# A change to a kernel

A Trainium2 kernel in Tile. Each change is traced through the code before it is run; then its result is given, and at the end why.

## The inputs

From the reference program:

~~~python
D_MODEL = 1024
BATCH = 1
SEQ = 256
DEPTH = 2
GRID_W = 64
CTX_LEN = 256
HEAD_DIM = 64
NORM_EPS = 1e-6
POOL_WIDTH = D_MODEL // 4
POOL_WINDOWS = (2, 4, 8, 16)
POOL_GROUP = POOL_WIDTH // 4
GLA_WIDTH = D_MODEL // 4
GLA_DK = 64
GLA_DV = 64
GLA_HEADS = GLA_WIDTH // GLA_DV
GLA_GATE_RANK = 16
GLA_GATE_NORM = 16.0
GLA_CHUNK = 64
ATTN_WIDTH = D_MODEL // 2
ATTN_Q_HEADS = ATTN_WIDTH // HEAD_DIM
ATTN_KV_HEADS = ATTN_Q_HEADS // 4
ATTN_KV_WIDTH = ATTN_KV_HEADS * HEAD_DIM
Q_BLOCK = 128
ROPE_THETA = 10000.0
MLP_HIDDEN = 4 * D_MODEL
IN_SIZES = (POOL_WIDTH,
            GLA_HEADS * GLA_DK, GLA_HEADS * GLA_DK,
            GLA_WIDTH, GLA_WIDTH,
            GLA_GATE_RANK, GLA_GATE_RANK,
            ATTN_WIDTH, ATTN_KV_WIDTH, ATTN_KV_WIDTH)
IN_WIDTH = sum(IN_SIZES)
MIX_WIDTH = POOL_WIDTH + GLA_WIDTH + ATTN_WIDTH
N_MIXERS = 2
RMS_EPS = 1e-6
L2_EPS = 1e-6
GDN_HEADS = 8
GDN_DK = 128
GDN_DV = 128
GDN_CONV = 4
GDN_CHUNK = 64
N_DIL_GROUPS = 3
def setup_inputs(seed=0):
    out = dict(first_inputs(seed))
    for name, value in second_inputs(seed + 1).items():
        if name != "x":
            out[name + "_2"] = value
    return out
def setup_inputs(seed=0):
    import zlib
    import numpy as np
    out = dict(_drawn_inputs(seed))
    spreads = {}
    factors = {'g_mix': 2.881,
     'b_gate': 7.24,
     'g_gla': 7.588,
     'g_q': 8.0,
     'g_k': 8.0,
     'norm_mix_2': 4.828,
     'norm_ffn_2': 5.134,
     'gdn_norm_w_2': 8.0,
     'dil_q_norm_2': 23.267,
     'dil_k_norm_2': 21.939}
    for name, (base, spread) in spreads.items():
        noise = np.random.default_rng([zlib.crc32(name.encode()), seed]).standard_normal(out[name].shape)
        drawn = base * np.exp(spread * noise) if base else spread * noise
        out[name] = __import__('jax').numpy.asarray(drawn.astype(out[name].dtype))
    for name, factor in factors.items():
        out[name] = (out[name] * factor).astype(out[name].dtype)
    return out
~~~

## The kernel

This version passes the check below. Parts that the changes do not touch are left out, as marked.

~~~python
from contextlib import ExitStack
import numpy as np
import concourse.bass as bass
import concourse.tile as tile
from concourse import mybir
F32 = mybir.dt.float32
FR = mybir.dt.float32r
U8 = mybir.dt.uint8
I32 = mybir.dt.int32
AF = mybir.ActivationFunctionType
OP = mybir.AluOpType
AX = mybir.AxisListType
PSUM = bass.MemoryType.PSUM
D = 1024
NT = 256
LEVELS = (64, 32, 16, 8, 4, 2, 1)
EPS = 1e-6
CTX, LAT = 0, 1
# ... lines 19 to 21 left out
class Net:
    def __init__(self, ctx, tc, a, out, dbg=None):
        self.ctx, self.tc, self.nc, self.a, self.out = ctx, tc, tc.nc, a, out
# ... lines 25 to 29 left out
        self.P = ctx.enter_context(tc.tile_pool(name="ps", bufs=1, space=PSUM))
        self.S = None
# ... lines 32 to 34 left out
    def tile(self, shape, dt=F32, name="t", bufs=1, pool=None):
        return (pool or self.S).tile(shape, dt, name=name, bufs=bufs)
    def thread(self, th):
        self.th = th
    def ps(self, tag=None):
        tag = tag or self.th
        return self.P.tile([128, 512], F32, name="ps_" + tag, bufs={"m": 3, "a": 2, "b": 2, "o": 1}[tag])
# ... lines 42 to 58 left out
    def mm(self, out, lhsT, rhs, start, stop):
        self.nc.tensor.matmul(out, lhsT, rhs, start=start, stop=stop)
# ... lines 61 to 86 left out
    def proj_a(self, acts, src, done, cols=(0, 512), tags=("m",), between=None):
        c0, c1 = cols
        nkb = src.shape[0]
        pss = [[self.ps(tags[(2 * s + i) % len(tags)]) for i in range(2)] for s in range(len(acts))]
# ... lines 91 to 106 left out
    def proj_2a(self, act, src, done, first, tail=None, tail_at=0):
        nkb = src[0].shape[0]
        pss = [[self.ps("m"), self.ps("m")], [self.ps("m"), self.ps("o")]]
# ... lines 110 to 127 left out
    def proj_b(self, acts, src, done, fts=(0, 1, 2, 3), tags=("m",), between=None):
        nkb = src.shape[0]
        nb = len(fts) // 2
        cols = (fts[0] * 128, fts[-1] * 128 + 128)
        pss = [[self.ps(tags[(nb * s + i) % len(tags)]) for i in range(nb)] for s in range(len(acts))]
        for b in range(nkb):
            parts = self.load_split(src[b], cols)
            if between:
                between(b)
            for i, (wh, wl) in enumerate(parts):
                kt = 2 * b + i
                last = kt == 2 * nkb - 1
                for s, (hh, hl) in enumerate(acts):
                    for n, f in enumerate(fts):
                        p = pss[s][n // 2][:, (n % 2) * 256:(n % 2) * 256 + 256]
                        w = slice(f * 128, f * 128 + 128)
                        self.mm(p, wh[:, w], hh[:, kt, :], kt == 0 and n % 2 == 0, False)
                        self.mm(p, wh[:, w], hl[:, kt, :], False, False)
                        self.mm(p, wl[:, w], hh[:, kt, :], False, last and n % 2 == 1)
        for s in range(len(acts)):
            for n in range(nb):
                done(s, n, pss[s][n])
# ... lines 150 to 209 left out
        return self.R.tile(list(shape), F32, name="k4", bufs=6)
# ... lines 211 to 231 left out
    def turn_part(self, xs, q):
        ps = self.ps()
        for k in range(2):
            kt = 2 * q + k
            for tt in range(2):
                self.nc.tensor.transpose(ps[:, k * 256 + tt * 128:k * 256 + tt * 128 + 128],
                                         xs[tt][:, kt * 128:kt * 128 + 128], self.ident[:])
# ... lines 239 to 245 left out
    def norm_t(self, x, G, sh, later=False, hold=False):
        hh, hl = self.act_tile()
        xs = [self.k4() for _ in range(2)]
# ... lines 249 to 259 left out
    def gain_t(self, x, G, final=None):
# ... lines 261 to 263 left out
        y = [self.k4() for _ in range(2)] if final is not None else None
        def half(n):
            sl = slice(512 * n, 512 * n + 512)
# ... lines 267 to 272 left out
            for i, v in enumerate((x, y) if y else (x,)):
                if i:
                    for tt in range(2):
                        nc.vector.tensor_mul(y[tt][:, sl], x[tt][:, sl], final[:, sl])
                junk = [self.R.tile([128, 512], F32, name="gt", bufs=2) for _ in range(2)]
                self.half_ms([t[:, sl] for t in v], [t[:] for t in junk], ss[:, 2 * i + n])
        def finish():
            r = self.R.tile([128, 2], F32, name="rn", bufs=2)
            if y is None:
# ... lines 282 to 284 left out
            nc.vector.scalar_tensor_tensor(e[:], ss[:, 0], EPS, ss[:, 1], op0=OP.add, op1=OP.add)
            nc.vector.scalar_tensor_tensor(e[:], e[:], EPS, ss[:, 2], op0=OP.mult, op1=OP.add)
# ... lines 287 to 291 left out
        return half, finish
    def row(self, r):
        nc = self.nc
        row = self.R.tile([128, 256], F32, name="rrow", bufs=1)
        ps = self.ps("b")
        for tt in range(2):
            nc.tensor.transpose(ps[:, tt * 128:tt * 128 + 128], r[:, tt:tt + 1].to_broadcast([128, 128]),
                                self.ident[:])
        nc.scalar.copy(row[:], ps[:, 0:256])
        return row
    def norm_early(self, streams):
        xs, r = [], []
        for x in streams:
            xs.append([self.k4() for _ in range(2)])
            r.append(self.token_r(x, xs[-1]))
        for n, x in enumerate(streams):
            xt = [self.k4((128, 4, 256)) for _ in range(2)]
            for q in range(4):
                self.scale_part(xs[n], x, r[n], q)
            for q in range(4):
                ps = self.turn_part(xs[n], q)
                self.nc.scalar.copy(xt[q // 2][:, 2 * (q % 2):2 * (q % 2) + 2],
# ... lines 314 to 318 left out
    def mod_setup(self):
        nc = self.nc
        cc = self.stage(nc.gpsimd, self.a["cc"], [128, 8, 32])
        self.ident = self.const("ident", [128, 128])
        self.bmod = self.const("b_mod", [128, 2, 48])
        self.sc = self.C.tile([128, 8, 32], F32, name="silu_c", bufs=1)
        nc.scalar.activation(self.sc[:], cc, AF.Silu)
        self.mcol = [self.C.tile([128, 48, 2], F32, name=f"mcol{l}", bufs=1) for l in range(2)]
    def mod(self, l, chunks, tag="m", halves=(0, 1), raws=None):
        nc = self.nc
        nb = 2 * len(halves)
        for ch in chunks:
            ps = self.ps(tag)
            for n, h in enumerate(halves):
                cols = slice(256 * n, 256 * n + 256)
                for g in range(2):
                    raw = raws.pop(0) if raws else self.W.tile([128, 4, 256], F32, name="raw", bufs=3)
                    nc.sync.dma_start(raw[:], self.a["w_mod"][l, ch, h, g])
                    for j in range(4):
                        self.mm(ps[32 * j:32 * j + 32, cols], self.sc[:, 4 * g + j, :], raw[:, j, :],
                                g == 0, g == 1)
            P = self.R.tile([128, 512], F32, name="gt", bufs=2)
            nc.scalar.copy(P[:, 0:128 * nb], ps[:, 0:128 * nb])
            pt = self.ps(tag)
            for b in range(nb):
                nc.tensor.transpose(pt[:, b * 128:b * 128 + 128], P[:, b * 128:b * 128 + 128], self.ident[:])
            f0 = 4 * ch + 2 * halves[0]
            m = self.mcol[l][:, f0:f0 + nb, :]
            nc.vector.tensor_reduce(m, pt[:, 0:128 * nb].rearrange("p (b j v) -> p b v j", b=nb, j=4)[:, :, 0:2, :],
# ... lines 348 to 353 stand in the diff
        res = [(self.C.tile([128, 8], F32, name=f"G{l}{which}{v}", bufs=1), sh[:, :, v]) for v in range(2)]
        def part(k0, k1):
            for v in range(2):
                self.nc.vector.scalar_tensor_tensor(res[v][0][:, k0:k1], sc[:, k0:k1, v], 1.0, g[:, k0:k1],
                                                    op0=OP.add, op1=OP.mult)
        if parts:
            return res[::-1], part
        part(0, 8)
        return res[::-1]
    def gate_row(self, l, which, v):
        nc = self.nc
        g = self.R.tile([128, 1024], F32, name="ga", bufs=1)
        for n in range(2):
            ps = self.ps()
            for k in range(4):
                col = 16 + 24 * which + 4 * n + k
                nc.tensor.transpose(ps[:, k * 128:k * 128 + 128],
                                    self.mcol[l][:, col, v:v + 1].to_broadcast([128, 128]), self.ident[:])
            nc.scalar.copy(g[:, n * 512:n * 512 + 512], ps[:])
        return g
    def layer_consts(self, l, c):
# ... lines 375 to 383 left out
        for key, sc in (("gq", 0.125), ("gk", 1.0)):
            g = self.stage(nc.sync, a["g_q" if key == "gq" else "g_k"][l], [128, 2, 64])
            C = p.tile([128, 2, 64], F32, name=key + "C", bufs=1)
            S = p.tile([128, 2, 64], F32, name=key + "S", bufs=1)
            for tt in range(2):
                nc.vector.scalar_tensor_tensor(C[:, tt], rope[:, 0, tt], sc, g[:, 0],
                                               op0=OP.mult, op1=OP.mult)
                nc.vector.scalar_tensor_tensor(S[:, tt], rope[:, 1, tt], sc, g[:, 1],
                                               op0=OP.mult, op1=OP.mult)
            c[key + "C"], c[key + "S"] = C, S
            if key == "gq":
                c["gqr"] = p.tile([128, 64], F32, name="gqr", bufs=1)
                nc.vector.tensor_scalar_mul(c["gqr"][:], g[:, 0], sc)
        return c
    def key_tiles(self, l):
        return {"layer": l, "KS": self.tile([128, 2, 512], FR, name="KS"), "KL": self.tile([128, 2, 512], FR, name="KL"),
                "V": self.tile([128, 4, 128], name="V")}
    def w_in_steps(self, l, acts, streams, c, last_ctx=False, between=None, late=None):
        nc, a = self.nc, self.a
        src = a["w_in"][l]
        U = [{} for _ in acts]
        full = not last_ctx
        for s, u in enumerate(U):
            def four():
                return self.k4() if streams[s] == l else self.tile([128, 1024], name="ux", bufs=4)
            u["qk"] = four()[:].rearrange("p (a t w c) -> p a t w c", a=2, t=2, w=2)
            g = four()
            u["gv"] = g[:, 0:512].rearrange("p (t c) -> p t c", t=2)
# ... lines 412 to 418 left out
        def done_qk(s, n, ps):
            which = n if full else 1
            o = U[s]["qk"][:, :, :, which, :]
# ... lines 422 to 426 left out
        two = len(acts) == 2
        even = ("m", "m", "m", "o") if two else ("m",)
        odd = ("a", "a", "b", "b") if two else ("m",)
        self.proj_b(acts, src[0], done_qk, fts=(0, 1, 2, 3) if full else (2, 3), tags=even,
                    between=between)
# ... lines 432 to 436 left out
        for s, (hh, hl) in enumerate(acts):
            ps = self.ps()
            for kt in range(8):
                self.mm(ps[0:32, 0:256], rh[:, kt, :], hh[:, kt, :], kt == 0, False)
                self.mm(ps[0:32, 0:256], rl[:, kt, :], hh[:, kt, :], False, False)
                self.mm(ps[0:32, 0:256], rh[:, kt, :], hl[:, kt, :], False, kt == 7)
            nc.vector.memset(U[s]["rT"], 0.0)
            nc.vector.memset(U[s]["rT"][32:33], 1.0)
            nc.scalar.copy(U[s]["rT"][0:32], ps[0:32, 0:256])
        yield U
        def done_p(s, tt, ps):
            if full:
                nc.scalar.copy(U[s]["p"][:, tt], ps[:, 0:256])
            nc.vector.tensor_copy(U[s]["gv"][:, tt], ps[:, 256:512])
# ... lines 451 to 454 left out
        def done_g(s, tt, ps):
            if full:
                copies.append(nc.scalar.copy(U[s]["gs"][:, tt], ps[:, 0:256]))
            nc.vector.tensor_copy(U[s]["kraw"][:, tt], ps[:, 256:384])
            nc.vector.tensor_copy(c["V"][:, 2 * streams[s] + tt], ps[:, 384:512])
        self.proj_a(acts, src[2], done_g, cols=cols, tags=even)
        if full:
            last = copies[-1]
            for u in U:
# ... lines 464 to 467 left out
        if full:
            def done_q(s, tt, ps):
                nc.scalar.copy(U[s]["qraw"][:, tt], ps[:])
            self.proj_a(acts, src[3], done_q, tags=late or odd)
    def pool_mix(self, u, c, mix):
        nc = self.nc
        hh, hl = mix
        ps = self.ps()
        parts = ((0, 0, 136, 0), (1, 136, 256, 152), (1, 120, 136, 136))
        for pair in range(2):
            band = [self.tmp() for _ in range(2)]
            for half in range(2):
                nc.gpsimd.dma_start(band[half][:, 0:272], self.a["band"][:, 2 * pair + half])
            for n, (tt, t0, t1, c0) in enumerate(parts):
                for half in range(2):
                    g = 2 * pair + half
                    self.mm(ps[64 * half:64 * half + 64, pair * 256 + t0:pair * 256 + t1],
                            u["p"][:, tt, g * 64:g * 64 + 64], band[half][:, c0:c0 + t1 - t0],
                            pair == 0 and n == 0, pair == 1 and n == 2)
        m = self.tmp()
        nc.scalar.copy(m[:], ps[:])
        ps = self.ps()
        for pair in range(2):
            self.mm(ps[:, pair * 256:pair * 256 + 256], c["wpool"][:, pair], m[:, pair * 256:pair * 256 + 256],
                    True, True)
        y = self.tmp()[:].rearrange("p (a t) -> p a t", a=2)
        nc.vector.tensor_tensor(y, ps[:].rearrange("p (a t) -> p a t", a=2),
                                c["spool"][:].unsqueeze(2).to_broadcast([128, 2, 256]), OP.mult)
        self.split_evac(hh[:, 0:2], hl[:, 0:2], y)
    def gla_gates(self, u, c, pair, tables=False):
        nc = self.nc
        ps = self.ps()
        for tt in range(2):
            self.mm(ps[:, tt * 256:tt * 256 + 256], u["rT"][:, tt * 128:tt * 128 + 128],
                    c["gate"][:, pair * 256:pair * 256 + 256], True, True)
# ... lines 503 to 508 left out
        nc.scalar.activation(t[:], t[:], AF.Exp, scale=-1.0)
        nc.scalar.activation(t[:], t[:], AF.Ln, bias=1.0)
        nc.vector.scalar_tensor_tensor(e[:], ps[:], 0.0, t[:], op0=OP.min, op1=OP.subtract)
        lh = self.tile([128, 2, 2, 128], FR, name="la_h", bufs=1)
        ll = self.tile([128, 2, 2, 128], FR, name="la_l", bufs=1)
        self.split_evac(lh[:], ll[:], e[:].rearrange("p (t d c) -> p t d c", t=2, d=2))
        return lh, ll
    def gla_exp(self, la, d, c0, n, out):
        ps = self.ps()
        for tt in range(2):
# ... lines 519 to 555 stand in the diff
        qk = u["qk"][:, pair]
        gv = u["gv"][:, :, pair * 128:pair * 128 + 128]
        la = self.gla_gates(u, c, pair, tables=c["layer"] == 0 and stream == CTX and pair == 0)
        dec = self.tile([128, 2, 2, 256], name="dec", bufs=1)
# ... lines 560 to 592 stand in the diff
                st = state[d, 0 if tt == d else 1, pair]
                if st is not None:
                    qd = self.tile([128, 128], name="qd", bufs=1)
                    nc.vector.tensor_tensor(qd[:], qk[:, tt, 0], dec[:, d, tt, 0:128], OP.mult)
                    jobs.append((tt * 128, 128, qd[:], st[:]))
            for h in range(2):
                jobs.append((tt * 128 + h * 64, 64, at[:, h, tt], gv[:, tt, h * 64:h * 64 + 64]))
        ps = self.ps()
        for n, (c0, w, lhsT, rhs) in enumerate(jobs):
            self.mm(ps[:, c0:c0 + w], lhsT, rhs, n == 0, n == len(jobs) - 1)
        nc.scalar.copy(o[:, pair], ps[:, 0:256].rearrange("p (t c) -> p t c", t=2))
    def gla(self, u, c, state, stream, want_out=True):
        o = u["qk"][:, :, :, 0, :] if want_out else None
        for pair in range(2):
            self.gla_pair(u, c, pair, state, stream, o)
        return lambda mix: self.gla_out(u, c, o, *mix)
    def gla_out(self, u, c, o, hh, hl):
# ... lines 610 to 612 left out
        nc.vector.tensor_tensor(g4, g4, c["ggla"][:].unsqueeze(1).unsqueeze(1).to_broadcast([128, 2, 4, 64]), OP.mult)
# ... lines 614 to 616 left out
        nc.vector.tensor_reduce(ss[:], sq[:].rearrange("p (h e) -> p h e", e=64), axis=AX.X, op=OP.add)
        r = self.rsqrt(ss[:], 8, 1.0 / 64.0)
        for pair in range(2):
            oo = o[:, pair].rearrange("p t (h e) -> p t h e", e=64)
            rr = r[:, 4 * pair:4 * pair + 4].rearrange("p (t h) -> p t h", t=2).unsqueeze(3)
            nc.vector.tensor_tensor(oo, oo, rr.to_broadcast([128, 2, 2, 64]), OP.mult)
            nc.vector.tensor_tensor(oo, oo, g4[:, :, 2 * pair:2 * pair + 2], OP.mult)
        ps = self.ps()
        for tt in range(2):
            for f in range(2):
                nc.tensor.transpose(ps[:, f * 256 + tt * 128:f * 256 + tt * 128 + 128], o[:, f, tt], self.ident[:])
        self.split_evac(hh[:, 2:4], hl[:, 2:4], ps[:].rearrange("p (f t) -> p f t", f=2))
    def qk_prep(self, u, c, stream, want_q=True):
# ... lines 630 to 633 left out
        for tt in range(2):
            parts = [(u["kraw"], 0, 2)] + ([(u["qraw"], 2, 8)] if want_q else [])
            for raw, h0, n in parts:
                sq = self.tmp()
                nc.scalar.activation(sq[:, 0:n * 64], raw[:, tt], AF.Square)
                nc.vector.tensor_reduce(ss3[:, tt, h0:h0 + n], sq[:, 0:n * 64].rearrange("p (h e) -> p h e", e=64),
                                        axis=AX.X, op=OP.add)
# ... lines 641 to 644 left out
        for tt in range(2):
            jobs = [("k", u["kraw"], 0, 2)] + ([("q", u["qraw"], 2, 8)] if want_q else [])
            for nm, raw, h0, n in jobs:
                x = raw[:, tt].rearrange("p (h e) -> p h e", e=64)
                nc.vector.tensor_tensor(x, x, r3[:, tt, h0:h0 + n].unsqueeze(2).to_broadcast([128, n, 64]), OP.mult)
                if stream == LAT:
                    t1 = self.tmp()
                    t3 = t1[:, 0:n * 64].rearrange("p (h e) -> p h e", e=64)
                    S = c["g" + nm + "S"][:, tt].rearrange("p (a x e) -> p a x e", a=2, x=2)
                    x5 = raw[:, tt].rearrange("p (h a x e) -> p h a x e", a=2, x=2, e=16)
                    t5 = t1[:, 0:n * 64].rearrange("p (h a x e) -> p h a x e", a=2, x=2, e=16)
                    for s in range(2):
                        nc.vector.tensor_tensor(t5[:, :, :, s], x5[:, :, :, 1 - s],
                                                S[:, :, s].unsqueeze(1).to_broadcast([128, n, 2, 16]), OP.mult)
                    nc.vector.tensor_tensor(x, x, c["g" + nm + "C"][:, tt].unsqueeze(1).to_broadcast([128, n, 64]),
                                            OP.mult)
                    nc.vector.tensor_tensor(x, x, t3, OP.add)
                if nm == "k":
                    kd = self.tmp()[:, 0:256].rearrange("p (k a e) -> p k a e", k=2, a=2)
                    nc.vector.tensor_copy(kd, x.unsqueeze(2).to_broadcast([128, 2, 2, 64]))
                    for kvh in range(2):
                        nc.tensor.transpose(kps[:, kvh * 256 + tt * 128:kvh * 256 + tt * 128 + 128],
                                            kd[:, kvh].rearrange("p a e -> p (a e)"), self.ident[:])
                else:
                    if stream == CTX:
                        nc.vector.tensor_tensor(x, x, c["gqr"][:].unsqueeze(1).to_broadcast([128, 8, 64]), OP.mult)
                    for kvh in range(2):
                        hs = slice(4 * kvh, 4 * kvh + 4)
# ... lines 673 to 675 left out
                        nc.scalar.copy(hi, x[:, hs])
                        nc.vector.tensor_sub(t4[:, :, 1 - kvh], x[:, hs], hi.bitcast(F32))
                        nc.scalar.copy(qs[:, hs, tt * 128:tt * 128 + 128],
                                       self.four_t(lambda h: t[:, h * 128:h * 128 + 128]))
        i = kps[:].rearrange("p (f t) -> p f t", f=2)
        sl = slice(256 * stream, 256 * stream + 256)
        for kvh in range(2):
            hi, lo = c["KS"][:, kvh, sl], c["KL"][:, kvh, sl]
            if stream == LAT:
# ... lines 685 to 688 left out
    def attend(self, qs, c, mix, nk):
        nc = self.nc
        hh, hl = mix
        KS, KL, V = c["KS"], c["KL"], c["V"]
        n = nk * 128
        units = [(tt, j) for tt in range(2) for j in range(4)]
        P, PT, po = {}, {}, {}
        def soft(i):
            tt, j = units[i]
            P[i] = []
            for kvh in range(2):
                q = qs[:, 4 * kvh + j, tt * 128:tt * 128 + 128]
                ps = self.ps()
                self.mm(ps[:, 0:n], q, KS[:, kvh, 0:n], True, False)
                self.mm(ps[:, 0:n], q, KL[:, kvh, 0:n], False, True)
                nm, l, rl = self.small(1, "nm"), self.small(1, "l"), self.small(1, "rl")
                nc.vector.tensor_reduce(nm[:], ps[:, 0:n], axis=AX.X, op=OP.max, negate=True)
                p = self.tmp()
                P[i].append(p)
                nc.scalar.activation(p[:, 0:n], ps[:, 0:n], AF.Exp, bias=nm[:], accum_out=l[:])
                nc.vector.reciprocal(rl[:], l[:])
                if c["layer"] and kvh == 0:
                    nc.vector.tensor_scalar_mul(p[:, 0:n], p[:, 0:n], rl[:])
                else:
                    nc.scalar.activation(p[:, 0:n], p[:, 0:n], AF.Copy, scale=rl[:])
        def turn(i):
            g, jj = divmod(i, 2)
            if jj == 0:
# ... lines 717 to 723 stand in the diff
        def values(g):
            tt, j = units[2 * g]
            if j == 0:
                po[0] = self.ps("o")
            o = po[0]
            for kt in range(nk):
                for kvh in (1, 0):
                    b = slice(64 * kvh, 64 * kvh + 64)
                    self.mm(o[b, j * 128:j * 128 + 256], V[:, kt, b], PT[g][kvh][:, kt], kt == 0, kt == nk - 1)
            if j == 2:
                sl = (slice(None), slice(4, 8), slice(tt * 128, tt * 128 + 128))
# ... lines 735 to 742 left out
    def add_gated(self, x, ga):
        nc = self.nc
        def done(n):
            def f(s, tt, ps):
                sl = slice(n * 512, n * 512 + 512)
                t = self.R.tile([128, 512], F32, name="gt", bufs=2)
                nc.vector.tensor_tensor(t[:], ps[:], ga[:, sl], OP.mult)
                nc.vector.tensor_add(x[tt][:, sl], x[tt][:, sl], t[:])
            return f
        return done
    def w_out(self, l, mix, x, ga, between=None):
        for n in range(2):
            if n and between:
                between()
            self.proj_a([mix], self.a["w_out"][l, n], self.add_gated(x, ga)(n))
    def new_state(self):
        return {(d, 0, pair): None for d in range(2) for pair in range(2)}
    def mix_gla(self, u, c, state, s, want=True):
        if s == LAT:
            for d in range(2):
                for pair in range(2):
                    state[d, 0, pair] = state[d, 2, pair]
        self.thread("a")
        out = self.gla(u, c, state, s, want_out=want)
        self.thread("m")
        return out
# ... lines 769 to 774 left out
    def mix_attend(self, u, c, mix, s):
        self.thread("b")
        qs = self.qk_prep(u, c, s, want_q=mix is not None)
        if mix is not None:
            self.pool_mix(u, c, mix)
            self.attend(qs, c, mix, 2 if s == CTX else 4)
        self.thread("m")
    def first_block(self):
# ... lines 783 to 789 left out
        with ExitStack() as es:
            self.S = es.enter_context(tc.tile_pool(name="mixer", bufs=1))
            p = self.S
            x = [[p.tile([128, 1024], F32, name=f"ctx{tt}", bufs=1) for tt in range(2)], xl]
            for s, nm in ((CTX, "ctx"), (LAT, "x")):
                for tt in range(2):
                    nc.sync.dma_start(x[s][tt][:], a[nm][tt * 128:tt * 128 + 128])
            gm = self.const("g_mix", [128, 2, 8])
            turned = self.norm_early((x[CTX], x[LAT]))
            early = [next(turned)]
            G, gain = self.mod_gain(0, 0, gm[:, 0], parts=True)
            acts = [self.act_tile() for s in (CTX, LAT)]
            def quarter(q, raws=None):
                self.mod(0, (q // 2, 2 + q // 2), "a", halves=(q % 2,), raws=raws)
                gain(2 * q, 2 * q + 2)
            def late(q):
# ... lines 806 to 812 stand in the diff
            early.append(next(turned))
            late(0)
            gp = self.const("g_mlp", [128, 2, 8])
            c = self.key_tiles(0)
            def between(b):
                if b < 3:
                    quarter(b + 1, first)
                    late(b + 1)
            steps = self.w_in_steps(0, acts, (CTX, LAT), c, between=between, late=("m", "m", "m", "o"))
            U = next(steps)
            next(steps)
            self.layer_consts(0, c)
            self.xmask = p.tile([128, 7, 128], U8, name="xmask", bufs=1)
            stg = self.W.tile([128, 1024], F32, name="raw", bufs=3)
            nc.sync.dma_start(stg[:, 0:896], a["xmask"])
            nc.vector.tensor_copy(self.xmask[:].rearrange("p a b -> p (a b)"), stg[:, 0:896])
            self.cm = []
            for d in range(2):
                t = p.tile([128, 1152], FR, name=f"cm{d}", bufs=1)
                for h in range(2):
                    stg = self.W.tile([128, 1024], F32, name="raw", bufs=3)
                    nc.sync.dma_start(stg[:, 0:576], a["cm"][d, :, h * 576:h * 576 + 576])
                    nc.vector.tensor_copy(t[:, h * 576:h * 576 + 576], stg[:, 0:576])
                self.cm.append(t)
            state = self.new_state()
# ... lines 838 to 844 stand in the diff
            self.w_out(0, mix, x[CTX], self.gate_row(0, 0, 1))
            act = self.norm_t(x[CTX], *G2[CTX])
# ... lines 847 to 853 stand in the diff
            self.w_out(0, mix, x[LAT], self.gate_row(0, 0, 0))
            turn()
            act, turn = self.norm_t(x[LAT], *G2[LAT], later=True)
            c = self.key_tiles(1)
            self.layer_consts(1, c)
# ... lines 859 to 878 stand in the diff
            self.dbg("mix11", mix)
            G2 = self.mod_gain(1, 1, gp[:, 1])
            self.w_out(1, mix, x[LAT], self.gate_row(1, 0, 0))
            act = self.norm_t(x[LAT], *G2[LAT], hold=True)
            ga = self.gate_row(1, 1, 0)
            gf = p.tile([128, 1024], F32, name="ux", bufs=4)
            nc.sync.dma_start(gf[:], a["g_final"])
            gfin = self.const("g_fin", [128, 8], eng=nc.sync)
            nm = self.const("norm_mix", [128, 2, 8], eng=nc.sync)
            nc.vector.tensor_mul(gfin[:], gfin[:], nm[:, 0])
            half, finish = self.gain_t(x[LAT], gfin, gf)
            self.mlp(1, act, x[LAT], ga, tail=lambda: half(0))
            half(1)
# ... lines 892 to 894 left out
        return xl, norm
    def add_to(self, x, r=None):
        nc = self.nc
        def done(n):
            def f(s, tt, ps):
                sl = slice(n * 512, n * 512 + 512)
                if r is None:
                    nc.vector.tensor_add(x[tt][:, sl], x[tt][:, sl], ps[:])
                else:
                    nc.vector.scalar_tensor_tensor(x[tt][:, sl], ps[:], r[:, tt:tt + 1], x[tt][:, sl],
# ... lines 905 to 911 stand in the diff
            k0, k1 = 8 * g, min(8 * g + 8, kts)
            for n in range(2):
                pss = [self.ps("m") for _ in range(2)]
# ... lines 915 to 920 stand in the diff
                        for tt in range(2):
                            t = slice(tt * 128, tt * 128 + 128)
                            self.mm(pss[tt][:], hh[:, kt % 4, t], wh[:], kt == k0, False)
                            self.mm(pss[tt][:], hl[:, kt % 4, t], wh[:], False, False)
                            self.mm(pss[tt][:], hh[:, kt % 4, t], wl[:], False, kt == k1 - 1)
                for tt in range(2):
                    done(n)(0, tt, pss[tt])
        def do_up(p):
            if p < npair:
                hh = self.R.tile([128, 4, 256], FR, name="k4", bufs=6)
                hl = self.R.tile([128, 4, 256], FR, name="k4", bufs=6)
                up(p, hh, hl)
                hid[p] = (hh, hl)
        do_up(0)
        if early:
            early()
        do_up(1)
        for g in range(-(-npair // 2)):
# ... lines 939 to 945 stand in the diff
                r = self.R.tile([128, 512], F32, name="gt", bufs=2)
                nc.scalar.activation(r[:], ps[:], AF.Relu)
# ... lines 948 to 955 stand in the diff
        row = []
        def up(p, hh, hl):
            for c in range(2 * p, min(2 * p + 2, 11)):
                r = self.R.tile([128, 512], F32, name="gt", bufs=2)
                def done(s, n, ps):
                    if n == 0:
                        g = r[:].rearrange("p (f t) -> p f t", f=2)
                        nc.vector.tensor_tensor(g, ps[:].rearrange("p (f t) -> p f t", f=2),
                                                row[0][:].unsqueeze(1).to_broadcast([128, 2, 256]), OP.mult)
                        nc.scalar.activation(r[:], r[:], AF.Silu)
# ... lines 966 to 969 left out
                self.proj_b([act], self.a["ffn_w_in"][l, c], done, tags=("m", "a", "m", "b"),
                            between=None if row else lambda b: b == 2 and row.append(self.row(rn)))
        self.two_layer(up, self.a["ffn_w_out"][l], 22, self.add_to(x, rn), tail)
    def gdn_gates(self, act, rn, k):
# ... lines 974 to 980 left out
        ps = self.ps()
        for kt in range(8):
            self.mm(ps[0:16, 0:256], wh[:, kt], hh[:, kt, :], kt == 0, False)
            self.mm(ps[0:16, 0:256], wl[:, kt], hh[:, kt, :], False, False)
            self.mm(ps[0:16, 0:256], wh[:, kt], hl[:, kt, :], False, kt == 7)
        ab = self.tile([16, 256], name="ab")
        nc.scalar.copy(ab[:], ps[0:16, 0:256])
        ps = self.ps()
        for tt in range(2):
            nc.tensor.transpose(ps[:, tt * 16:tt * 16 + 16], ab[:, tt * 128:tt * 128 + 128], self.ident[0:16, 0:16])
# ... lines 991 to 993 left out
        bc = lambda t: t[:].unsqueeze(1).to_broadcast([128, 2, 8])
# ... lines 995 to 997 left out
        for tt in range(2):
            nc.vector.scalar_tensor_tensor(x[:, tt], p3[:, tt, 0:8], rn[:, tt:tt + 1], k["dt"][:],
                                           op0=OP.mult, op1=OP.add)
# ... lines 1001 to 1015 left out
        nc.vector.scalar_tensor_tensor(x[:], x[:], 0.0, y[:], op0=OP.max, op1=OP.add)
# ... lines 1017 to 1020 left out
    def gdn_decays(self, gt, k):
# ... lines 1022 to 1024 left out
        ps = self.ps()
        for tt in range(2):
            self.mm(ps[:, tt * 8:tt * 8 + 8], k["upper"][:], g[:, tt], True, True)
        for tt in range(2):
            self.mm(ps[:, 16 + tt * 8:24 + tt * 8], k["below"][:], g[:, tt], True, True)
# ... lines 1030 to 1035 left out
    def conv(self, act, row, src, ft0, k, between=None):
        nc = self.nc
        out = self.k4((128, 4, 256))
        def done(s, n, ps):
            u = self.R.tile([128, 2, 256], F32, name="gt", bufs=2)
            nc.vector.tensor_tensor(u[:], ps[:].rearrange("p (f t) -> p f t", f=2),
                                    row[0][:].unsqueeze(1).to_broadcast([128, 2, 256]), OP.mult)
            for f in range(2):
# ... lines 1044 to 1048 left out
                for sh in range(1, 4):
                    nc.vector.scalar_tensor_tensor(y[:, sh:256], p[:, 0:256 - sh], w[:, 3 - sh:4 - sh], y[:, sh:256],
                                                op0=OP.mult, op1=OP.add)
# ... lines 1052 to 1055 left out
        self.proj_b([act], src, done, between=between)
        return out
    def four_t(self, src):
        ps = self.ps()
        for h in range(4):
            self.nc.tensor.transpose(ps[:, h * 128:h * 128 + 128], src(h), self.ident[:])
        return ps[:].rearrange("p (h c) -> p h c", h=4)
    def four_mm(self, jobs):
        ps = self.ps()
# ... lines 1065 to 1070 left out
    def t4(self, name, bufs=1):
# ... lines 1072 to 1074 left out
    def gdn_exps(self, hb, tt, gt, k):
        nc = self.nc
        gB = self.four_mm(lambda h: [(gt["g"][:, tt, 4 * hb + h:4 * hb + h + 1].to_broadcast([128, 128]), k["upper"][:])])
        E = gt["E", hb, tt] = self.t4(f"E{hb}")
        for h in range(4):
            nc.scalar.activation(E[:, h], gB[:, h], AF.Relu, bias=gt["gc"][:, tt, 4 * hb + h:4 * hb + h + 1], scale=-1.0)
        if tt == 1:
            qd = gt["qd", hb] = self.t4(f"qd{hb}")
            nc.scalar.activation(qd[:], gB, AF.Exp)
        return nc.scalar.activation(E[:], E[:], AF.Exp, scale=-1.0)
    def gdn_chunk(self, hb, tt, kc, qc, vc, gt, k, o, S):
# ... lines 1086 to 1090 left out
        ps = self.four_t(lambda h: kc[:, h, tok])
# ... lines 1092 to 1096 left out
        col = lambda name: self.tile([128, 4], name=name + self.th, bufs=2)
# ... lines 1098 to 1101 left out
        kt = self.t4("kt")
# ... lines 1103 to 1108 left out
        E = gt["E", hb, tt]
        if tt == 1:
            qd = gt["qd", hb]
            nc.vector.tensor_tensor(qd[:], qd[:], qc[:, :, tok], OP.mult)
        AT, qk = self.t4("AT"), self.t4("qk")
# ... lines 1114 to 1120 left out
        ps = self.ps()
# ... lines 1122 to 1127 left out
        U, T = self.t4("U"), self.t4("T")
# ... lines 1129 to 1140 left out
        if tt == 0:
            nc.vector.tensor_tensor(v[:], self.four_mm(lambda h: [(U[:, h], vb[:, h])]), b4(br[:]), OP.mult)
            st = S[hb] = self.t4("S")
            nc.scalar.copy(st[:], self.four_mm(lambda h: [(kt[:, h], v[:, h])]))
            ps = self.four_mm(lambda h: [(qk[:, h], v[:, h])])
        else:
            st = S[hb]
# ... lines 1148 to 1156 left out
        self.nc.gpsimd.tensor_tensor(m[:], AT[:], k["lev"][:, i].unsqueeze(1).to_broadcast([128, 4, 128]), OP.mult)
        return m
    def gdn(self, norm, x, tail):
# ... lines 1160 to 1168 left out
        S = {}
        row = []
# ... lines 1171 to 1173 left out
        self.after = None
# ... lines 1175 to 1190 left out
        for n in range(2):
            def done(s, tt, ps):
# ... lines 1193 to 1218 left out
    def dilated(self, norm, x, tail):
# ... lines 1220 to 1228 left out
        L = [self.tile([128, 3, 384], name=f"L{h}") for h in range(8)]
        for g in range(3):
            if g == 0:
                negd = self.const("negd", [128, 3, 384], pool=self.S, eng=nc.sync)
            qk = []
            for w in range(2):
                t = self.tile([128, 4, 256], name=f"dqk{w}")
                qk.append(t)
                def done(s, tt, ps):
# ... lines 1238 to 1251 left out
            for pair in range(4):
                pss = [self.ps(t) for t in "ab"]
# ... lines 1254 to 1263 left out
        for g in range(3):
            def done(s, tt, ps):
# ... lines 1266 to 1268 left out
        for pair in range(4):
            PTs = []
            for half in range(2):
                self.thread("ab"[half])
                h = 2 * pair + half
                PT = [self.tile([128, 3, 128], name=f"dPT{i}" + self.th) for i in range(3)]
                PTs.append(PT)
                for tt in range(2):
                    n = 128 * (tt + 1)
                    p = L[h][:, :, 128 * tt:128 * tt + n]
                    nm, l, rl = self.small(1, "nm"), self.small(1, "l"), self.small(1, "rl")
# ... lines 1280 to 1305 left out
    def second_block(self, x, norm):
# ... lines 1307 to 1309 left out
        for l in range(2):
            half, finish = self.gain_t(x, gf[:, l])
# ... lines 1312 to 1316 left out
            if l == 0:
                half, finish = self.gain_t(x, gm[:, 1])
# ... lines 1319 to 1337 left out
def _tables():
# ... lines 1339 to 1349 left out
    for li, s in enumerate(LEVELS):
        low = (np.arange(128 // (2 * s))[:, None] * 2 * s + np.arange(s)).reshape(-1)
        mid = (low // (2 * s)) * 2 * s + s
        up = low + s
# ... lines 1354 to 1371 left out
    lev = np.zeros((128, 7, 128), f)
    for li, s in enumerate(LEVELS):
# ... lines 1374 to 1387 left out
        for tt in range(2):
# ... lines 1389 to 1409 left out
    for pair in range(2):
# ... lines 1411 to 1465 left out
~~~

## The check

Each version is built for the chip and then run in the instruction-level simulator with its race detector on. The run must end, and the outputs must be finite and agree with the reference within bounds. A version can fail by a data race, a semaphore race, a deadlock, NaN or inf, wrong values, a read of memory that it has not written, or a refusal by the build. The simulator fills memory that was never written with NaN and refuses most reads of bytes that still belong to an earlier tile. Tile gives a tile its slot at its first write; tiles of one tag take their slots in the order in which the code first writes them, while other ready work may be reordered; a deadlock over slots is found when the kernel is built. The race detector takes semaphore waits and drains, with what follows from them, as order. Queue order serves between TensorE's matmuls and transposes, except in the row-tile case below; on another engine it does not order a compute instruction's write after an earlier compute instruction's read, whatever the distance. It also counts as data races, when nothing orders them, two engines on one PSUM bank and 32-partition quadrant, reads included; two matmuls from different row tiles of one tiling mode into one bank and quadrant; and two Pool instructions in which different Q7 cores both read or both write the same 16 partitions, the cores being counted from each operand's start partition. A wait on an engine's compute instruction covers its earlier compute instructions. Most reads of SBUF or PSUM bytes last written under another tensor's name are refused, padding included.

## Change 1, to the kernel above

~~~diff
--- before.py
+++ after.py
@@ -348,6 +348,15 @@
                                     axis=AX.X, op=OP.add)
             nc.vector.tensor_tensor(m, m, self.bmod[:, l, f0:f0 + nb].unsqueeze(2).to_broadcast([128, nb, 2]),
                                     OP.add)
+    def mod_steps(self, l, chunks, every, raws):
+        todo = [(ch, h) for ch in chunks for h in range(2)]
+        calls = [0]
+        def step():
+            calls[0] += 1
+            if todo and calls[0] % every == 0:
+                ch, h = todo.pop(0)
+                self.mod(l, (ch,), "b", halves=(h,), raws=raws())
+        return step
     def mod_gain(self, l, which, g, parts=False):
         m = self.mcol[l]
         sh, sc = m[:, 24 * which:24 * which + 8], m[:, 24 * which + 8:24 * which + 16]
@@ -519,37 +528,47 @@
             for k in range(2):
                 self.mm(ps[:, tt * n:tt * n + n], la[k][:, tt, d, :], self.cm[d][:, c0:c0 + n], k == 0, k == 1)
         self.nc.scalar.activation(out, ps[:, 0:2 * n].rearrange("p (t c) -> p t c", t=2), AF.Exp, scale=1.0 / 16.0)
-    def gla_intra(self, qk, la):
+    def gla_intra(self, qk, la, extras=()):
         nc = self.nc
         at = self.tile([128, 2, 2, 128], name="at", bufs=1)
+        extras = list(extras)
         def scores(L):
-            pss = [self.ps() for _ in range(2)]
+            ps = self.ps()
             for tt in range(2):
                 for h in range(2):
                     b = slice(64 * h, 64 * h + 64)
-                    self.mm(pss[h][:, tt * 128:tt * 128 + 128], L[b, tt, 1], L[b, tt, 0], True, True)
-            return [ps[:, 0:256].rearrange("p (t c) -> p t c", t=2) for ps in pss]
-        for h, s in enumerate(scores(qk)):
-            nc.scalar.copy(at[:, h], s)
+                    c = h * 256 + tt * 128
+                    self.mm(ps[:, c:c + 128], L[b, tt, 1], L[b, tt, 0], True, True)
+            return ps[:].rearrange("p (h t c) -> p h t c", h=2, t=2)
+        def exps(g):
+            n = 128 * len(LEVELS[2 * g:2 * g + 2])
+            Es = [self.tile([128, 2, 256], name="E", bufs=2) for _ in range(2)]
+            for d in range(2):
+                self.gla_exp(la, d, 256 + 256 * g, n, Es[d][:, :, 0:n])
+            return Es
+        Es = exps(0)
+        nc.scalar.copy(at[:], scores(qk))
         for g in range(4):
-            levels = LEVELS[2 * g:2 * g + 2]
-            n = 128 * len(levels)
-            E = self.tile([128, 2, 2, 256], name="E", bufs=1)
+            E = Es
+            Ls = [(s, self.tile([128, 2, 2, 128], name="lev", bufs=2)) for s in LEVELS[2 * g:2 * g + 2]]
             for d in range(2):
-                self.gla_exp(la, d, 256 + 256 * g, n, E[:, d, :, 0:n])
-            for li, s in enumerate(levels):
-                L = self.tile([128, 2, 2, 128], name="lev", bufs=2)
-                for d in range(2):
+                for li, (s, L) in enumerate(Ls):
                     for w in range(2):
                         half = (1 - w) if d == 0 else w
                         o = L[:, :, w].rearrange("p a (b h s) -> p a b h s", h=2, s=s)[:, :, :, half]
                         i = qk[:, :, w].rearrange("p a (b h s) -> p a b h s", h=2, s=s)[:, :, :, half]
                         e0 = li * 128 + w * 64
-                        e = E[:, d, :, e0:e0 + 64].rearrange("p a (b s) -> p a b s", s=s)
+                        e = E[d][:, :, e0:e0 + 64].rearrange("p a (b s) -> p a b s", s=s)
                         nc.vector.tensor_tensor(o, i, e, OP.mult)
-                m = self.xmask[:, LEVELS.index(s)].unsqueeze(1).to_broadcast([128, 2, 128])
-                for h, sc in enumerate(scores(L)):
-                    nc.vector.copy_predicated(at[:, h], m, sc)
+            if g < 3:
+                Es = exps(g + 1)
+            for s, L in Ls:
+                m = self.xmask[:, LEVELS.index(s)].unsqueeze(1).unsqueeze(1).to_broadcast([128, 2, 2, 128])
+                nc.vector.copy_predicated(at[:], m, scores(L))
+            if extras:
+                extras.pop(0)()
+        for f in extras:
+            f()
         return at
     def gla_pair(self, u, c, pair, state, stream, o):
         nc = self.nc
@@ -560,33 +579,34 @@
         for d in range(2):
             self.gla_exp(la, d, 0, 256, dec[:, d])
         final = stream == CTX
-        for d in range(2):
-            for n, tt in enumerate((d, 1 - d)):
-                if n == 1 and not final:
-                    continue
-                kt = self.tile([128, 128], name="qd", bufs=1)
-                nc.vector.tensor_tensor(kt[:], qk[:, tt, 1], dec[:, d, tt, 128:256], OP.mult)
-                ps = self.ps()
-                nc.tensor.transpose(ps[:, 0:128], kt[:], self.ident[:])
-                ktt = self.tile([128, 128], name="ktt", bufs=1)
-                nc.scalar.copy(ktt[:], ps[:, 0:128])
-                ps = self.ps()
-                self.mm(ps[:, 0:128], ktt[:], gv[:, tt], True, True)
-                new = self.tile([128, 128], name=f"st{d}{n}{stream}" + (str(pair) if n else ""), bufs=1)
-                nc.vector.memset(new[:], 0.0)
-                old = state[d, n, pair]
-                col = 127 if d == 0 else 0
-                for half in range(2):
-                    b = slice(64 * half, 64 * half + 64)
-                    if old is None:
-                        nc.vector.tensor_copy(new[b, b], ps[b, b])
-                    else:
-                        nc.vector.scalar_tensor_tensor(new[b, b], old[b, b], dec[b, d, tt, col:col + 1], ps[b, b],
-                                                       op0=OP.mult, op1=OP.add)
-                state[d, n + 1, pair] = new
+        def step(d, n, tt):
+            kt = self.tile([128, 128], name="qd", bufs=1)
+            nc.vector.tensor_tensor(kt[:], qk[:, tt, 1], dec[:, d, tt, 128:256], OP.mult)
+            ps = self.ps()
+            nc.tensor.transpose(ps[:, 0:128], kt[:], self.ident[:])
+            ktt = self.tile([128, 128], name="ktt", bufs=1)
+            nc.scalar.copy(ktt[:], ps[:, 0:128])
+            ps = self.ps()
+            self.mm(ps[:, 0:128], ktt[:], gv[:, tt], True, True)
+            new = self.tile([128, 128], name=f"st{d}{n}{stream}" + (str(pair) if n else ""), bufs=1)
+            nc.vector.memset(new[:], 0.0)
+            old = state[d, n, pair]
+            col = 127 if d == 0 else 0
+            for half in range(2):
+                b = slice(64 * half, 64 * half + 64)
+                if old is None:
+                    nc.vector.tensor_copy(new[b, b], ps[b, b])
+                else:
+                    nc.vector.scalar_tensor_tensor(new[b, b], old[b, b], dec[b, d, tt, col:col + 1], ps[b, b],
+                                                   op0=OP.mult, op1=OP.add)
+            state[d, n + 1, pair] = new
+        steps = [lambda d=d, n=n, tt=tt: step(d, n, tt) for n in range(2 if final else 1) for d in range(2)
+                 for tt in ((d, 1 - d)[n],)]
         if o is None:
+            for f in steps:
+                f()
             return
-        at = self.gla_intra(qk, la)
+        at = self.gla_intra(qk, la, steps)
         jobs = []
         for tt in range(2):
             for d in range(2):
@@ -717,7 +737,7 @@
                 PT[g] = [self.tile([128, 4, 2, 128], name="PT", bufs=2) for _ in range(2)]
             for kvh in range(2):
                 p = P[i][kvh]
-                ps = self.ps()
+                ps = self.ps("m" if c["layer"] else None)
                 for kt in range(nk):
                     nc.tensor.transpose(ps[:, kt * 128:kt * 128 + 128], p[:, kt * 128:kt * 128 + 128], self.ident[:])
                 nc.scalar.copy(PT[g][kvh][:, 0:nk, jj], ps[:, 0:n].rearrange("p (k t) -> p k t", k=nk))
@@ -806,7 +826,8 @@
                 for s in (CTX, LAT):
                     self.norm_late(early[s], acts[s], *G[s], (q,))
             first = [self.tile([128, 4, 256], name="ux", bufs=4) for i in range(4)]
-            first += [self.tile([128, 2, 2, 256], name=nm)[:].rearrange("p a b c -> p (a b) c") for nm in ("dec", "E")]
+            first.append(self.tile([128, 2, 2, 256], name="dec")[:].rearrange("p a b c -> p (a b) c"))
+            first.append(self.tile([128, 4, 2, 128], name="PT", bufs=2)[:].rearrange("p a b c -> p a (b c)"))
             qs = self.tile([128, 8, 256], FR, name="qs")
             first += [qs[:, 4 * i:4 * i + 4].bitcast(F32) for i in range(2)]
             quarter(0, first)
@@ -838,7 +859,6 @@
             out = self.mix_gla(U[CTX], c, state, CTX)
             next(steps, None)
             self.mod(0, range(4, 12))
-            self.mod(1, range(4))
             mix = self.mix_out(out)
             self.mix_attend(U[CTX], c, mix, CTX)
             G2 = self.mod_gain(0, 1, gp[:, 0])
@@ -847,7 +867,7 @@
             out = self.mix_gla(U[LAT], c, state, LAT)
             mix = self.mix_out(out)
             self.mix_attend(U[LAT], c, mix, LAT)
-            self.mlp(0, act, x[CTX], self.gate_row(0, 1, 1))
+            self.mlp(0, act, x[CTX], self.gate_row(0, 1, 1), side=self.mod_steps(1, range(4), 7, lambda: [self.tile([128, 4, 256], name='ux', bufs=4) for _ in range(2)]))
             self.dbg("x00", x[CTX])
             G = self.mod_gain(1, 0, gm[:, 1])
             ac, turn = self.norm_t(x[CTX], *G[CTX], later=True)
@@ -859,20 +879,19 @@
             steps = self.w_in_steps(1, [ac], (CTX,), c, last_ctx=True)
             U = next(steps)
             turn()
-            self.mlp(0, act, x[LAT], self.gate_row(0, 1, 0))
+            self.mlp(0, act, x[LAT], self.gate_row(0, 1, 0), side=self.mod_steps(1, range(4, 12), 4, lambda: [self.tile([128, 4, 256], name=f'ctx{i}') for i in range(2)]))
             self.dbg("x01", x[LAT])
             act, turn = self.norm_t(x[LAT], *G[LAT], later=True)
             for _ in steps:
                 pass
+            state = self.new_state()
+            self.mix_gla(U[CTX], c, state, CTX, want=False)
             turn()
             steps = self.w_in_steps(1, [act], (LAT,), c)
-            state = self.new_state()
             U += next(steps)
             next(steps)
-            self.mix_gla(U[CTX], c, state, CTX, want=False)
+            next(steps, None)
             out = self.mix_gla(U[LAT], c, state, LAT)
-            next(steps, None)
-            self.mod(1, range(4, 12))
             self.mix_attend(U[CTX], c, None, CTX)
             mix = self.mix_out(out)
             self.mix_attend(U[LAT], c, mix, LAT)
@@ -905,7 +924,7 @@
                                                    op0=OP.mult, op1=OP.add)
             return f
         return done
-    def two_layer(self, up, down_src, kts, done, tail=None, early=None):
+    def two_layer(self, up, down_src, kts, done, tail=None, early=None, side=None):
         npair = -(-kts // 4)
         hid = {}
         def down(g):
@@ -915,6 +934,8 @@
                 for b in range(k0 // 2, k1 // 2):
                     if tail and n == 1 and k1 == kts and b == (k0 + k1) // 4:
                         tail()
+                    if side:
+                        side()
                     hh, hl = hid[b // 2]
                     for i, (wh, wl) in enumerate(self.load_split(down_src[n, b])):
                         kt = 2 * b + i
@@ -939,7 +960,7 @@
             do_up(2 * g + 2)
             down(g)
             do_up(2 * g + 3)
-    def mlp(self, l, act, x, ga, tail=None, early=None):
+    def mlp(self, l, act, x, ga, tail=None, early=None, side=None):
         nc = self.nc
         def up(p, hh, hl):
             def done(s, n, ps):
@@ -948,8 +969,8 @@
                 nc.vector.tensor_mul(r[:], r[:], r[:])
                 self.split_evac(hh[:, 2 * n:2 * n + 2], hl[:, 2 * n:2 * n + 2],
                                 r[:].rearrange("p (f t) -> p f t", f=2))
-            self.proj_b([act], self.a["w_up"][l, p], done)
-        self.two_layer(up, self.a["w_down"][l], 32, self.add_gated(x, ga), tail, early)
+            self.proj_b([act], self.a["w_up"][l, p], done, between=(lambda b: side()) if side else None)
+        self.two_layer(up, self.a["w_down"][l], 32, self.add_gated(x, ga), tail, early, side)
     def swiglu(self, l, norm, x, tail=None):
         nc = self.nc
         act, rn = norm
~~~

### Trace

1. The hunks, in order.
- `mod_steps`: new; every `every`-th call runs `mod` for one (chunk, half) on PSUM tag "b".
- `gla_intra`: `scores` takes one PSUM tile instead of two, columns `h * 256 + tt * 128`. `E` becomes two [128, 2, 256] tiles, `bufs=2`. Both `lev` tiles are taken per g. `at` is copied and predicated whole. `extras` run between levels.
- `gla_pair`: state updates become `step` closures, run inside `gla_intra` or at once when `o is None`.
- `turn` in `attend`: tag "m" in layer 1.
- `first`: the "E" staging tile is replaced by a "PT" tile.
- `mod(1, range(4))` and `mod(1, range(4, 12))` move into the two `mlp` calls, with raws under "ux" and "ctx0"/"ctx1".
- `mix_gla(U[CTX], ..., want=False)` moves ahead of the second `w_in_steps`; `next(steps, None)` moves ahead of `mix_gla(U[LAT])`.
- `two_layer` and `mlp` gain `side`.

2. `scores`, operands. `b = slice(64 * h, 64 * h + 64)` selects partitions of both operands: `self.mm(ps[:, c:c + 128], L[b, tt, 1], L[b, tt, 0], True, True)`. The contraction is 64 partitions, the output 128 partitions by 128 columns. The Trainium skill, "TensorE: Matmul & The Clock Gate", states that the row of the tile position comes from where the operands start in SBUF, and that matmuls in distinct row groups run concurrently. So h = 0 is row tile 0 and h = 1 is row tile 64, both with the same 64-row tiling. The four trips:
- tt 0, h 0: rows 0-63, columns 0-127
- tt 0, h 1: rows 64-127, columns 256-383
- tt 1, h 0: rows 0-63, columns 128-255
- tt 1, h 1: rows 64-127, columns 384-511

3. `scores`, banks. `self.ps()` gives [128, 512] fp32, 2048 bytes a partition, exactly one bank. All four outputs lie in that bank and cover `ps[:, ...]`, all four quadrants. Does anything order trip 1 against trip 2? They write disjoint columns from disjoint SBUF partitions, so neither reads what the other writes. In the first call the inputs are `qk`, written earlier, so both are ready together. No instruction of another engine touches this tile between them; the first reader is `nc.scalar.copy(at[:], scores(qk))`, after all four. What is left is TensorE queue order, and the check does not accept it across row tiles. The Trainium skill, "PSUM — Partial Sum Buffer", states that different row tiles cannot use one bank at the same time, that software has to synchronise them, and that two such writes into one bank and quadrant raise the collision error. The removed line `pss = [self.ps() for _ in range(2)]` with `pss[h]` kept each row tile in a bank of its own. That separation is gone, and two row tiles now write one bank unordered.

4. `scores`, written-bits. Each matmul has `True, True`. A start clears bits over the bank but leaves data, and nothing accumulates afterwards. All 512 columns are written before the read, so values alone would hold.

5. `E` slots. `exps(0)` takes both slots (d = 0, then d = 1). In g = 0 the VectorE multiplies read `E[0]` then `E[1]`, and only afterwards does `exps(1)` write new tiles. Each new tile needs the release of an old one whose readers come earlier in the code and need only `lev` slots. For g = 3, `LEVELS[6:8]` has one level, n = 128, `e0` is 0 or 64, and reads end at column 127 of the written `0:n`. In bounds, no cycle.

6. `lev` slots. Two tiles per g, `bufs=2`. For w = 0, d = 0 writes half 1 and d = 1 writes half 0; for w = 1 the reverse. Each `L` is whole once d = 1 ends, before `scores(L)`. The tiles of g + 1 need the matmuls of g, which need only an "a" bank. Tag "a" has two slots, and every tile in `gla_exp`, `scores` and `step` is read right after it is written, so one is always freed.

7. `copy_predicated(at[:], m, scores(L))`. The mask is a [128, 2, 2, 128] broadcast of `xmask`, starting at partition 0 like `at`. One input is in PSUM, within the one allowed. Whether the builder takes a mask with two broadcast dims in `copy_predicated` cannot be read from the printed lines.

8. `steps`. For CTX the order is (d0, n0, tt0), (d1, n0, tt1), (d0, n1, tt1), (d1, n1, tt0), one per g. `old = state[d, n, pair]` for n = 1 is set two steps earlier by `state[d, n + 1, pair] = new`. For LAT two steps run at g = 0 and 1. `jobs` reads `state` after `gla_intra` returns, when all are set.

9. `side` counts. Per `mlp`: 8 `up` calls with `nkb` blocks each, and 4 g by 2 n by 4 b = 32 calls in `down`. The shape of `w_up` is left out; with kt running over 8, `nkb` is 4, giving 32 more, 64 in all. First call: 8 jobs at every 7th, last at call 56. Second: 16 jobs at every 4th, last at call 64. `mod_gain(1, 0)` reads columns 0-15, chunks 0-3, written by the first. `mod_gain(1, 1)` and the layer 1 gates come after the second. Covered.

10. Raw tags. The first `mlp` takes "ux" tiles after `U[CTX]` of layer 0 has been consumed by `mix_out` and `mix_attend`; `U[LAT]` of layer 0 has `streams[s] != l` and holds "ux" until its `mix_attend`, also earlier in the code. The second takes `ctx0`/`ctx1`, [128, 4, 256] fp32 = 4096 bytes, the size of `x[CTX]`. The last printed use of `x[CTX]` is `norm_t(x[CTX], ..., later=True)`, whose `turn()` precedes that `mlp`. Each raw is filled by `dma_start(raw[:], ...)` before its matmuls. With a single half, `nb` is 2 and 256 columns are written and copied.

11. `first`. The "PT" view is [128, 4, 256] with `bufs=2` as in `turn`, DMA-written before use and read out before `attend`. In `mod`, the outputs `ps[32 * j:32 * j + 32]` are column tiles in separate quadrants with full-row operands, which the bank rule of step 3 permits.

12. Reordered layer 1. `mix_gla(U[CTX], want=False)` now follows the drained `steps`, so `gv` is written. `turn` on "m" reads each tile directly after its transposes. How `k4` and "ux" slots are held through the moved `next(steps, None)` depends on lines left out.

13. Weighing. Step 3 is the one fault shown by printed lines, and it holds on every schedule. It is met in the first `gla_intra`, layer 0, CTX, pair 0, ahead of the `mod_steps` work. The open points of steps 7 and 12 would show at build time, but no printed line establishes them. The forecast is a data race, a PSUM bank conflict between the h = 0 and h = 1 matmuls of `scores`.

Verdict before the run: it fails with a data race (chance of passing: 4 in 100).

### Result

The version failed with a data race.

~~~text
PsumBankConflict: PSUM bank conflict (core 0): PE WRITE(ps_a_998) and the earlier PE WRITE(ps_a_998) both use PSUM bank 4, partitions 0-31, and nothing orders them: the earlier instruction is PE instruction #494 and engine PE is only synchronized with PE instructions through #488. PSUM collision: two Tensor Engine matmuls from different row tiles (stationary operands at SBUF partitions 0 and 64, tiling mode 64x128) write the same PSUM bank quadrant (partitions 0-127 and 0-127) without ordering. The PE array runs different row tiles of one tiling mode concurrently; on trn2 this is NRT error 1004 (PSUM_COLLISION) at 4 or more fp32 columns per matmul and silently wrong sums at 1-2 columns.
Prior Instruction I-999 :  PE Matmult wait:S[Activation_49]>=100 out=[dt.float32@ps_a_998_set:[[512, 128], [1, 128]]] in=[dt.float32@k4_286_set:[[1024, 64], [1, 128]], dt.float32@k4_286_set+128:[[1024, 64], [1, 128]]] start_tensor_calc=True stop_tensor_calc=True tile_size=(64, 128) tile_position=(0, 0) 
Current Instruction I-1000 :  PE Matmult out=[dt.float32@ps_a_998_set+256:[[512, 128], [1, 128]]] in=[dt.float32@k4_286_set+65536:[[1024, 64], [1, 128]], dt.float32@k4_286_set+65664:[[1024, 64], [1, 128]]] start_tensor_calc=True stop_tensor_calc=True tile_size=(64, 128) tile_position=(64, 0) 
~~~

## Trying a fix

Step 3 found it: I-999 and I-1000 are trips 1 and 2, at SBUF partitions 0 and 64, both writing ps_a_998 in bank 4; the wait reaches only #488, not #494. Each h needs its own bank; tag "a" has two, so readers go per h.

~~~diff
--- before.py
+++ after.py
@@ -534,11 +534,10 @@
         extras = list(extras)
         def scores(L):
-            ps = self.ps()
+            pss = [self.ps() for _ in range(2)]
             for tt in range(2):
                 for h in range(2):
                     b = slice(64 * h, 64 * h + 64)
-                    c = h * 256 + tt * 128
-                    self.mm(ps[:, c:c + 128], L[b, tt, 1], L[b, tt, 0], True, True)
-            return ps[:].rearrange("p (h t c) -> p h t c", h=2, t=2)
+                    self.mm(pss[h][:, tt * 128:tt * 128 + 128], L[b, tt, 1], L[b, tt, 0], True, True)
+            return [ps[:, 0:256].rearrange("p (t c) -> p t c", t=2) for ps in pss]
         def exps(g):
             n = 128 * len(LEVELS[2 * g:2 * g + 2])
@@ -548,5 +547,6 @@
             return Es
         Es = exps(0)
-        nc.scalar.copy(at[:], scores(qk))
+        for h, sc in enumerate(scores(qk)):
+            nc.scalar.copy(at[:, h], sc)
         for g in range(4):
             E = Es
@@ -564,6 +564,7 @@
                 Es = exps(g + 1)
             for s, L in Ls:
-                m = self.xmask[:, LEVELS.index(s)].unsqueeze(1).unsqueeze(1).to_broadcast([128, 2, 2, 128])
-                nc.vector.copy_predicated(at[:], m, scores(L))
+                m = self.xmask[:, LEVELS.index(s)].unsqueeze(1).to_broadcast([128, 2, 128])
+                for h, sc in enumerate(scores(L)):
+                    nc.vector.copy_predicated(at[:, h], m, sc)
             if extras:
                 extras.pop(0)()
~~~

Each bank now receives only one row tile per call, and a slot's next tile waits for the reader of the last. The two tiles of scores take both slots of tag "a", but their readers follow at once, so no slot cycle arises. The mask returns to the form that passed before. What remains is a fault hidden behind this one: the moved mod calls, the "ux" and "ctx" raws and the reordered layer 1 rest partly on left-out lines. Chance of passing: 77 in 100.

The patched version passed the check.

The run confirms the cause, and the patch cures the fault, in the simulator; the patched version was not run on a chip. "the wait reaches only #488" misreads the message: the printed second matmul carries no wait, and 488 is how far "engine PE" is synchronized. The check met no fault hidden behind this one. The merged score tile and its whole-tile readers are given up; the rest of the change stays.

## Why change 1 failed

The rule comes from the Trainium skill, "PSUM — Partial Sum Buffer": different row tiles of one tiling mode must not write one bank and quadrant unsynchronised, even at disjoint columns. The page gives error 1004 from 4 fp32 columns up. These matmuls write 128, so a run on a chip would be expected to raise it too (not run). Before the change, one `self.ps()` tile for each `h` protected them.

The trace in hindsight. The forecast was right; step 3 decided it, on the trip table of step 2. Steps 1 and 6 count two `lev` tiles for every g, but g = 3 has one level and takes one tile, which changes nothing in the slot argument.

Step 7 left the two-broadcast mask open; the failing version built and ran, so the builder took it. Step 9 inferred `nkb` = 4 from a left-out shape, and step 12 rested on left-out lines for the `k4` and "ux" slots. The patched version keeps that code and passes, which settles both for the check only. The trace named no second fault, and the run showed none.

To carry over. When a change puts the outputs of several matmuls into one PSUM bank, check the start partition of each matmul's operands: writes from different row tiles of one tiling mode, such as 0 and 64, must not share a bank and quadrant unless they are explicitly ordered.
